# A change to a kernel

A Trainium2 kernel in Tile. Each change is traced through the code before it is run; then its result is given, and at the end why.

## The inputs

From the reference program:

~~~python
D_MODEL = 1024
BATCH = 1
SEQ = 512
DEPTH = 1
N_HEADS = 8
HEAD_DIM = 64
V_DIM = 2 * HEAD_DIM
QK_WIDTH = N_HEADS * 2 * HEAD_DIM
ATTN_WIDTH = N_HEADS * V_DIM
LRU_WIDTH = D_MODEL
LRU_BLOCKS = 8
LRU_BLOCK = LRU_WIDTH // LRU_BLOCKS
CONV_WIDTH = 4
LRU_C = 8.0
D_FF = 4 * D_MODEL
N_BUCKETS = 32
MAX_DISTANCE = 128
Q_BLOCK = 128
EPS = 1e-6
IN_WIDTH = 3 * QK_WIDTH // 2 * 0 + QK_WIDTH + QK_WIDTH + ATTN_WIDTH + 2 * LRU_WIDTH + 2 * D_MODEL
N_NSA_HEADS = 8
N_NSA_KV = 2
NSA_GROUP = N_NSA_HEADS // N_NSA_KV
N_FOX_HEADS = 8
D_NSA = N_NSA_HEADS * HEAD_DIM
D_FOX = N_FOX_HEADS * HEAD_DIM
D_MIX = D_NSA + D_FOX
D_KV = N_NSA_KV * HEAD_DIM
D_PROJ = D_NSA + 6 * D_KV + 3 * N_NSA_HEADS + 3 * D_FOX + N_FOX_HEADS
CMP_BLOCK = 32
CMP_STRIDE = 16
CMP_HIDDEN = 128
SEL_BLOCK = 64
SEL_TOPK = 16
WINDOW = 512
N_EXPERTS = 32
TOP_K = 4
D_FF_2 = D_MODEL
SWIGLU_LIMIT = 7.0
SWIGLU_ALPHA = 1.702
PLE_DIM = 256
NEG = -1e30
FORCED_SCORE = 1e9
_drawn_inputs = setup_inputs
def setup_inputs(seed=0):
    out = dict(first_inputs(seed))
    for name, value in second_inputs(seed + 1).items():
        if name != "x":
            out[name + "_2"] = value
    return out
def setup_inputs(seed=0):
    import zlib
    import numpy as np
    out = dict(_drawn_inputs(seed))
    spreads = {}
    factors = {'lambda_q1': 130.727,
     'b_rg_a': 8.0,
     'b_rg_x': 8.0,
     'ln1_2': 2.77,
     'pe_cmp_k_2': 5.148,
     'gn_nsa_2': 12.923,
     'gn_fox_2': 12.805,
     'b_router_2': 14.208,
     'b_up_2': 37.777,
     'b_down_2': 116.098,
     'ln_ple_2': 200.0,
     'ln_f_2': 22.443,
     'pe_cmp_v_2': 4.031,
     'ln2_2': 4.626}
    for name, (base, spread) in spreads.items():
        noise = np.random.default_rng([zlib.crc32(name.encode()), seed]).standard_normal(out[name].shape)
        drawn = base * np.exp(spread * noise) if base else spread * noise
        out[name] = __import__('jax').numpy.asarray(drawn.astype(out[name].dtype))
    for name, factor in factors.items():
        out[name] = (out[name] * factor).astype(out[name].dtype)
    return out
~~~

## The kernel

This version passes the check below. Parts that the changes do not touch are left out, as marked.

~~~python
import math
from contextlib import ExitStack
from functools import partial
import numpy as np
import concourse.bass as bass
import concourse.tile as tile
from concourse import mybir
from concourse.bass import ds
F32 = mybir.dt.float32
F32R = mybir.dt.float32r
BF = mybir.dt.bfloat16
I32 = mybir.dt.int32
U32 = mybir.dt.uint32
AF = mybir.ActivationFunctionType
OP = mybir.AluOpType
AX = mybir.AxisListType
# ... lines 17 to 21 left out
S, D, TB, KC = 512, 1024, 4, 8
NE, TT = 32, 128
GELU_C = 0.7978845608028654
CST = {"ident": (0, 128), "flip": (128, 128), "before": (256, 128), "ones": (384, 128),
# ... lines 26 to 28 left out
def constants():
    c = np.zeros((128, CSTW), np.float32)
    def put(name, a):
        o, n = CST[name]
        c[:, o:o + n] = np.asarray(a, np.float32).reshape(128, n)
# ... lines 34 to 62 left out
    oh = np.zeros((33, 640), np.float32)
# ... lines 64 to 69 left out
def chunks(w, cols=256):
    k, n = w.shape
    return np.ascontiguousarray(w.reshape(k // 128, 128, n // cols, cols).transpose(2, 1, 0, 3))
def lay_out(inp):
# ... lines 74 to 92 left out
    o["w_down"] = np.concatenate([chunks(a["w_down"][0][q * 1024:(q + 1) * 1024]) for q in range(4)])
    o["relb"] = np.concatenate([a["rel_bias"], np.ones((1, 8), np.float32)])
# ... lines 95 to 99 left out
    cols = [r(kc, 128), r(vc, 128), r(ks, 128), r(kw, 128)] + qn
    for j in range(4):
        cols += [r(qf + 128 * j, 128), r(kf + 128 * j, 128)]
    cols += [r(vs, 128), r(vw, 128), r(vf, 512)]
    o["w_in2"] = chunks(w2[:, np.concatenate(cols)])
    gf = np.zeros((D, 64), np.float32)
# ... lines 106 to 112 left out
    o["pe_c"] = np.concatenate([pair(a["pe_cmp_k_2"][0]), pair(a["pe_cmp_v_2"][0])], 2)
    o["w_out2"] = chunks(a["w_out_2"][0])
    o["w_r"] = chunks(a["w_router_2"][0], 32)[0]
    o["ln2c"] = rows8(a["ln2_2"][0])
    o["b_r"] = a["b_router_2"]
    o["w_up2"] = np.ascontiguousarray(
# ... lines 119 to 125 stand in the diff
    return {k: np.ascontiguousarray(v) for k, v in o.items()}
class K:
    def __init__(self, ctx, tc, a, out, dbg=None):
        self.ctx, self.tc, self.nc, self.a, self.out, self.dbg = ctx, tc, tc.nc, a, out, dbg
    def tap(self, name, ap):
        if self.dbg and name in self.dbg:
            self.nc.sync.dma_start(self.dbg[name], ap)
    def setup(self):
        tc, nc, ctx = self.tc, self.nc, self.ctx
        self.cp = ctx.enter_context(tc.tile_pool(name="cp", bufs=1))
        self.wp = ctx.enter_context(tc.tile_pool(name="wp", bufs=2))
        self.sm = ctx.enter_context(tc.tile_pool(name="sm", bufs=4))
        self.psum = ctx.enter_context(tc.tile_pool(name="ps", bufs=2, space=PSUM))
        self.dr = ctx.enter_context(tc.tile_pool(name="dr", bufs=1, space=DRAM))
        self.c = {}
        for n in ("ident", "nhalf", "flip", "ones"):
            o, w = CST[n]
            t = self.cp.tile([128, w], F32, name="c_" + n)
# ... lines 144 to 149 stand in the diff
        o, w = CST[n]
        t = pool.tile([128, w], F32, name="c_" + n)
        self.nc.scalar.dma_start(t, self.a["cst"][:, o:o + w])
        return t
    def pm(self, name, *dims):
        t = self.psum.tile([128, 512], F32, name=name)[:, :math.prod(dims)]
        if len(dims) == 1:
            return t
        ax = "abcd"[:len(dims)]
        return t.rearrange(f"p ({' '.join(ax)}) -> p {' '.join(ax)}", **dict(zip(ax, dims)))
    def load_w(self, src, to=None):
        nc = self.nc
        raw = self.wp.tile([128, 8, 256], F32, name="raw")
        nc.sync.dma_start(raw, src)
        wh, wl = to or [self.wp.tile([128, 8, 256], F32R, name=n) for n in ("wh", "wl")]
        nc.scalar.activation(wh, raw, AF.Copy)
        nc.vector.tensor_tensor(wl, raw, wh.bitcast(F32), op=OP.subtract)
        return wh, wl
    def rstd(self, ss, width):
        n = ss.shape[1]
        m = self.sm.tile([128, n], F32, name=f"rm{n}")
        self.nc.vector.tensor_scalar(m, ss, 1.0 / width, EPS, op0=OP.mult, op1=OP.add)
        r = self.sm.tile([128, n], F32, name=f"rs{n}")
        self.nc.gpsimd.tensor_tensor(r, m, self.c["nhalf"][:, :n], op=OP.pow)
        return r
    def split(self, hi, lo, src, scale=None):
        nc = self.nc
        if scale is None:
            nc.scalar.activation(hi, src, AF.Copy)
            nc.vector.tensor_tensor(lo, src, hi.bitcast(F32), op=OP.subtract)
        else:
            nc.scalar.activation(hi, src, AF.Copy, scale=scale)
            nc.vector.scalar_tensor_tensor(lo, src, scale, hi.bitcast(F32), op0=OP.mult, op1=OP.subtract)
# ... lines 183 to 185 left out
    def add_rows(self, ws, tb, act, j):
        p = self.pm("mm" if j % 2 else "lg", 256)
        self.n_mode(ws[j], tb, act, p)
        c = slice(j * 256, j * 256 + 256)
        self.nc.vector.tensor_tensor(self.x[:, tb, c], self.x[:, tb, c], p, op=OP.add)
# ... lines 191 to 194 left out
    def t_mode(self, w, m, act, ps, width=128, half=None):
        wh, wl = w
# ... lines 197 to 201 left out
    def n_mode(self, w, tb, act, ps, kc=KC):
        wh, wl = w
        ah, al = act
        c = slice(tb * 128, tb * 128 + 128)
        self.mm3(ps, [x for k in range(kc) for x in
                      ((ah[:, k, c], wh[:, k]), (ah[:, k, c], wl[:, k]), (al[:, k, c], wh[:, k]))])
    def gain(self, pool, i, bufs=1, queue=None):
# ... lines 209 to 212 left out
    def norm_rows(self, x, g, h, tb, segs=1):
        nc = self.nc
        ss = self.sm.tile([128, segs], F32, name="ss")
        w = D // segs
        for s in range(segs):
            c = slice(s * w, s * w + w)
            nc.scalar.activation(h[:, c], x[:, tb, c], AF.Square, accum_out=ss[:, s:s + 1])
        r = self.rstd(ss, w)
        for s in range(segs):
            c = slice(s * w, s * w + w)
            nc.vector.scalar_tensor_tensor(h[:, c], x[:, tb, c], r[:, s:s + 1], g[:, c], op0=OP.mult, op1=OP.mult)
        return r
# ... lines 225 to 247 left out
    def bt(self, n):
        return self.big.tile([128, KC, S], F32R, name=n)
    def xrows(self):
        return self.big.tile([128, TB, D], F32, name="b0")
    def block1(self):
        tc, nc, a = self.tc, self.nc, self.a
        hT = self.bt("b0"), self.bt("b1")
        self.rows, self.vs = {}, {}
        with tc.tile_pool(name="t0", bufs=1) as t0:
# ... lines 257 to 262 left out
                h = t0.tile([128, D], F32, name="hrow", bufs=2)
# ... lines 264 to 266 left out
        with tc.tile_pool(name="tn", bufs=2) as tn:
            self.tn = tn
            with tc.tile_pool(name="tr", bufs=2) as t1:
# ... lines 270 to 273 left out
            with tc.tile_pool(name="ta", bufs=2) as t1:
                self.attention1(t1, hT)
            with tc.tile_pool(name="tm", bufs=1) as tm:
# ... lines 277 to 283 left out
    def bias_table(self, t0):
# ... lines 285 to 295 left out
        oh = t0.tile([33, 640], F32, name="oh", bufs=1)
# ... lines 297 to 305 left out
        ws = [self.load_w(a["w_in"][j])]
# ... lines 307 to 333 left out
        rows, vs, heads = self.rows, self.vs, {}
# ... lines 335 to 350 left out
            bias = t1.tile([128, S], F32, name="bias")
# ... lines 352 to 354 left out
        late = []
# ... lines 356 to 372 left out
        for _ in fill:
# ... lines 374 to 387 left out
        pr = t0.tile([128, 64], F32, name="lprod", bufs=1)
# ... lines 389 to 395 left out
    def diff_block(self, t1, h, hh, qb, head, v):
        nc, attn, gs = self.nc, self.attn, self.gs
        q, k, bias = head
# ... lines 399 to 423 left out
        at = t1.tile([128, 4, 128], F32, name="at")
# ... lines 425 to 435 left out
        ss = self.sm.tile([128, TB], F32, name="ss4")
        nc.vector.tensor_reduce(ss, o, axis=AX.X, op=OP.add)
# ... lines 438 to 441 left out
        for tb in range(TB):
            nc.tensor.transpose(pt[:, tb], o[:, tb], self.ident)
        self.split(attn[0][:, h], attn[1][:, h], pt.rearrange("p t q -> p (t q)"), scale=gs[:, 2:3])
    def rnn(self, t1, hT):
        nc, a = self.nc, self.a
        rc = self.cp.tile([128, 8, 8], F32, name="rnn_c")
# ... lines 448 to 461 left out
        for j in range(4):
            wx = self.load_w(a["w_in"][12 + j])
            wg = self.load_w(a["w_in"][16 + j])
            for m in range(2):
# ... lines 466 to 475 left out
                for g in range(2):
                    pg = self.pm("lg", S)
# ... lines 478 to 502 left out
    def merge_part(self, j, hT):
        nc, a = self.nc, self.a
        part = self.part_a, self.part_r = self.row().rearrange("p (m t) -> p m t", m=2), [self.column(j % 2) for _ in range(2)]
# ... lines 506 to 515 left out
    def merge1(self, tm, hT):
# ... lines 517 to 533 left out
        for tb in range(TB):
            nc.scalar.dma_start(self.x[:, tb], a["x"][tb * 128:(tb + 1) * 128, :])
        ws = self.load_4(a["w_out"], ("b4", "b5"))
        self.h2 = self.bt("b2"), self.bt("b3")
        for tb in range(TB):
# ... lines 539 to 544 left out
    def mlp1(self, tm):
        nc, a = self.nc, self.a
        g = self.gain(tm, 2)
        for q in range(4):
            up = (self.bt("b4"), self.bt("b5")) if q % 2 == 0 else [tm.tile([128, KC, S], F32R, name=f"mg{i}") for i in range(2)]
            for c in range(4):
# ... lines 551 to 556 left out
                for m in range(2):
# ... lines 558 to 560 left out
                    nc.scalar.activation(r, ps[m], AF.Relu)
                    nc.vector.tensor_mul(r, r, r)
                    self.split(up[0][:, 2 * c + m], up[1][:, 2 * c + m], r)
            wd = a["w_down"][4 * q:4 * q + 4]
            if q < 3:
                for c in range(4):
                    w = self.load_w(wd[c])
                    for tb in range(TB):
                        p = self.pm("mm", 256)
                        self.n_mode(w, tb, up, p)
                        cc = slice(c * 256, c * 256 + 256)
                        nc.vector.tensor_tensor(self.x[:, tb, cc], self.x[:, tb, cc], p, op=OP.add)
                continue
            ws = self.load_4(wd, ("b4", "b5"))
            self.u = self.bt("b2"), self.bt("b3")
            for tb in range(TB):
                for j in range(4):
                    self.add_rows(ws, tb, up, j)
                h = self.row()
                self.norm_rows(self.x, g, h, tb)
                self.to_t(h, tb, *self.u)
    def block2(self):
        tc, a = self.tc, self.a
        self.acc = self.dr.tile([S + TT, D], F32, name="acc")
        self.xs = self.dr.tile([S + TT, D], F32, name="xs")
        with tc.tile_pool(name="t6", bufs=1) as t6:
            mix = self.attention2(t6, self.u)
        self.rts = ExitStack()
        self.rt = self.rts.enter_context(tc.tile_pool(name="rt", bufs=1))
        with tc.tile_pool(name="t7", bufs=1) as t7:
# ... lines 591 to 600 stand in the diff
        nc, a, tc = self.nc, self.a, self.tc
        self.o = o = self.big.tile([128, TB, D], F32, name="b1")
        qks = self.big.tile([128, 6, S], F32, name="b4")
        qn, ksw = [qks[:, i] for i in range(4)], [qks[:, 4 + i] for i in range(2)]
        vvn = self.big.tile([128, TB * D], F32, name="b5")
        vv = vvn[:, 0:TB * 768].rearrange("p (t c) -> p t c", t=TB)
        neg8 = vvn[:8, TB * 768:]
        f0, _ = CST["neg8"]
        nc.scalar.dma_start(neg8, a["cst"][:8, f0:f0 + 1024])
        dist = self.const(t6, "dist")
        qsc = self.const(t6, "qscale")
        off = [0, 128, 384, 768]
        late, heads = [], {}
        def v_chunk(i):
            w = self.load_w(a["w_in2"][8 + i])
            for t2 in range(2):
                p = self.pm("mm", 2, 256)
                for k in range(2):
                    self.n_mode(w, 2 * t2 + k, u, p[:, k])
                    if k == 0:
                        yield
                nc.scalar.activation(vv[:, 2 * t2:2 * t2 + 2, i * 256:i * 256 + 256], p, AF.Copy)
                yield
        def columns(i, done):
            w = self.load_w(a["w_in2"][i])
            for m in range(2):
                p = self.pm("mm", S)
                for half in range(2):
                    self.t_mode(w, m, u, p, half=half)
                    if half == 0:
                        yield
                done(m, p)
                yield
# ... lines 634 to 662 left out
            h = tx.tile([128, D], F32, name="hrow", bufs=2)
# ... lines 664 to 675 left out
        with tc.tile_pool(name="tf", bufs=1) as tf:
            run(v_chunk(1))
            with tc.tile_pool(name="tg", bufs=1) as tg:
# ... lines 679 to 682 left out
            def dense():
                yield from fox_qk(1)
                with tc.tile_pool(name="tk", bufs=1) as tk:
                    pkv = {}
                    yield from columns(0, pkv.__setitem__)
                    two = [fox_qk(2), self.compress(t6, tk, pkv, heads)]
# ... lines 689 to 713 left out
        with tc.tile_pool(name="tc", bufs=1) as tcp:
            self.compressed(t6, tcp, qn, *heads["c"], gate)
        with tc.tile_pool(name="tx", bufs=1) as tx:
            g = self.gain(tx, 6)
            mix = self.bt("b2"), self.bt("b3")
# ... lines 719 to 736 left out
    def map_block(self, tp, qb, q, k, bias, slope, s, pv, v, done, act=0, bank="lg"):
        nc = self.nc
        n = (qb + 1) * 128
        lg = self.pm(bank, S)
# ... lines 741 to 750 left out
        at = tp.tile([128, 4, 128], F32, name="at", bufs=3)
# ... lines 752 to 760 left out
    def gates(self, t6, tg, u):
# ... lines 762 to 764 left out
        wh = tg.tile([128, KC, 64], F32R, name="gfh")
        wl = tg.tile([128, KC, 64], F32R, name="gfl")
# ... lines 767 to 772 left out
        for tb in range(TB):
# ... lines 774 to 785 left out
        for tb in range(TB):
            nc.tensor.transpose(pc[:8, tb], z[:, tb], self.ident)
        ct = t6.tile([8, S], F32, name="ct")
        nc.vector.tensor_tensor_scan(ct, self.c["ones"][:8, 0:1].to_broadcast([8, S]), pc[:8].rearrange("p t q -> p (t q)"), 0.0, OP.mult, OP.add)
        pq = self.pm("tr", 4, 128)
        for tb in range(TB):
# ... lines 792 to 795 left out
    def compress(self, t6, tk, pkv, heads):
# ... lines 797 to 804 left out
        for i, p in sorted(pkv.items()):
            e = tk.tile([128, 16, 2, 31], F32, name="kve")
            for g in range(2):
                for par in range(2):
                    src = p[g * 64:g * 64 + 64, par:S]
                    src = bass.AP(tensor=src.tensor, offset=src.offset, ap=[list(src.ap[0]), [2, 16], [16, 31]])
                    rows = slice(par * 64, par * 64 + 64)
# ... lines 812 to 828 left out
            po = self.pm("lg", S)
# ... lines 830 to 848 left out
    def compressed(self, t6, tc, qn, kc, vc, gate):
# ... lines 850 to 855 left out
        for t2 in range(2):
# ... lines 857 to 861 left out
            lg = self.pm("lg", 2, 4, 2, 32)
            for u in range(2):
                qb = 2 * t2 + u
                for j in range(4):
                    nc.tensor.matmul(lg[:, u, j], qn[j][:, qb * 128:qb * 128 + 128], kc, start=True, stop=True)
            st = tc.tile([128, 16, 32], F32, name="cst")
            sv = st.rearrange("p (u j g) c -> p u j (g c)", u=2, j=4)
            for j in range(4):
                nc.vector.scalar_tensor_tensor(sv[:, :, j], lg[:, :, j].rearrange("p u g c -> p u (g c)"), 2.0 ** -(j + 1),
                                               cb[:, :, j].rearrange("p u g c -> p u (g c)"), op0=OP.mult, op1=OP.add)
            m = self.sm.tile([128, 16], F32, name="cmax")
            nc.vector.tensor_reduce(m, st, axis=AX.X, op=OP.max)
            nc.vector.tensor_tensor(st, st, m[:, :, None].to_broadcast([128, 16, 32]), op=OP.subtract)
            nc.scalar.activation(st, st, AF.Exp)
            s = self.sm.tile([128, 2, 4, 2], F32, name="csum")
            nc.vector.tensor_reduce(s.rearrange("p u j g -> p (u j g)"), st, axis=AX.X, op=OP.add)
# ... lines 878 to 884 left out
            for u in range(2):
                sv = st.rearrange("p (u j g) c -> p u g j c", u=2, j=4)
                rv = s.rearrange("p u j g -> p u g j")
                nc.vector.tensor_tensor(pn[:, u], sv[:, u], rv[:, u, :, :, None].to_broadcast([128, 2, 4, 32]), op=OP.mult)
            pt = self.pm("tr", 4, 128)
            for u in range(2):
                for g in range(2):
                    nc.tensor.transpose(pt[:, 2 * u + g], pn[:, u, g].rearrange("p j c -> p (j c)"), self.ident)
            at = t6.tile([128, 4, 128], F32, name="at", bufs=3)
            nc.scalar.activation(at, pt, AF.Copy)
            for u in range(2):
                po = self.pm("lg", 512)
                for g in range(2):
                    nc.tensor.matmul(po[:, g * 256:g * 256 + 256], at[:, 2 * u + g], vc[g].rearrange("p r d -> p (r d)"),
# ... lines 899 to 905 stand in the diff
        for n in range(2):
            self.fetch(n)
        with self.tc.issue_after(self.written.ins):
            for n in range(2, 4):
                self.fetch(n)
    def fetch(self, n, queue=None):
        if n < NE * 12:
            name, _, i = self.ORDER[n % 12]
            src = self.a[name][n // 12, i]
        elif n < NE * 12 + 5:
            i = n - NE * 12
            src = (self.a["w_pg"][i - 1] if i else self.a["w_ple"]).rearrange("p k f -> p (k f)")
        else:
# ... lines 919 to 940 stand in the diff
            h = mp.tile([128, 2, KC, 128], F32R, name="h")
            m["h"] = h[:, 0], h[:, 1]
            xb = mp.tile([128, 2, KC, 128], F32R, name="xb")
            m["xb"] = xb[:, 0], xb[:, 1]
            b5 = self.big.tile([128, 4, D], F32, name="b5")
            m["xg"] = [mp.tile([128, D], F32, name="xg"), b5[:, 0]]
            for i, n in enumerate(("y", "act", "actb")):
# ... lines 948 to 975 stand in the diff
                with tc.If((flags[e // 16] >> (e % 16)) & 1) as cmp:
# ... lines 977 to 984 stand in the diff
                    self.far(er, it)
        self.rts.close()
    def slot_tiles(self, mp, n):
        return {"q": mp.tile([128, 4, 6], F32, name=n + "q"), "f": mp.tile([128, 4], F32, name=n + "f"),
                "idx": mp.tile([128, 4, 1], I32, name=n + "i"), "w": mp.tile([128, 4], F32, name=n + "w")}
    def tr(self):
# ... lines 991 to 997 stand in the diff
    def scatter(self, y, sl, i):
        self.nc.gpsimd.indirect_dma_start(out=self.acc[:],
                                          out_offset=bass.IndirectOffsetOnAxis(ap=sl["idx"][:, i], axis=0), in_=y,
                                          in_offset=None, compute_op=OP.add)
    def flip(self, rows, to, h):
        p = self.tr()
        for k in range(4):
            self.nc.tensor.transpose(p[:, k], rows[:, (4 * h + k) * 128:(4 * h + k + 1) * 128], self.ident)
        self.split(to[0][:, 4 * h:4 * h + 4], to[1][:, 4 * h:4 * h + 4], p)
    def part(self, p, x, i, pair, one):
        nc = self.nc
        name, c, _ = self.ORDER[i]
# ... lines 1010 to 1030 stand in the diff
        if i < 8:
            return mm[(s + i // 2) % 4]
        return mm[(s + i % 2) % 4]
    def finish(self, e):
        nc, m = self.nc, self.m
        sl, i = m["sl"][e // 4 % 2], e % 4
        for c in range(2):
            nc.scalar.activation(m["y"][0][:, 512 * c:512 * c + 512], self.bank(e, 8 + c), AF.Copy, scale=sl["w"][:, i:i + 1])
        self.scatter(m["y"][0], sl, i)
    def expert(self, e, two):
        nc, m = self.nc, self.m
        one = m["one"][e % 2]
        x = m["x"][e % 2]
        sb = m["sl"][2]
        bb = m["bb"]
        if two:
            po = m["pos"]
            nc.vector.tensor_scalar(po, self.posm[:, :, e:e + 1], -128.0, None, op0=OP.add)
# ... lines 1049 to 1055 stand in the diff
            if i == 7:
                for h in range(2):
# ... lines 1058 to 1072 stand in the diff
                self.select(e + 1)
            if i in (3, 7):
                c = i // 4
                self.swiglu(self.bank(e, i - 3), self.bank(e, i - 1), m["act"][0][:, 512 * c:512 * c + 512])
            if i in (5, 9):
# ... lines 1078 to 1088 stand in the diff
            self.scatter(m["actb"][0], sb, 0)
    def far(self, er, it):
        nc, m, a = self.nc, self.m, self.a
        sb, jb, po, rw, one = m["sl"][2], m["jb"], m["pos"], m["rw"], m["one"][0]
# ... lines 1093 to 1099 stand in the diff
            self.flip(m["xg"][0], m["x"][0], h)
        keep = {(NE * 12 + i) % self.RAW for i in range(5)}
        free = [r for i, r in enumerate(self.raws) if i not in keep]
        for i in range(12):
# ... lines 1104 to 1111 stand in the diff
                self.flip(m["act"][0], m["h"], c)
        for c in range(2):
            nc.scalar.activation(m["y"][0][:, 512 * c:512 * c + 512], self.bank(0, 8 + c), AF.Copy, scale=sb["w"][:, 0:1])
        self.scatter(m["y"][0], sb, 0)
    def route_constants(self, t7):
        nc, a, rt = self.nc, self.a, self.rt
        self.iotab = rt.tile([128, 128], BF, name="iotab")
# ... lines 1119 to 1128 stand in the diff
        nc.scalar.dma_start(self.wr, a["w_r"])
        gc = t7.tile([128, KC], F32, name="gcol")
        nc.scalar.dma_start(gc, a["ln2c"])
        nc.vector.tensor_tensor(self.wr, self.wr, gc[:, :, None].to_broadcast([128, KC, NE]), op=OP.mult)
        self.br = t7.tile([128, NE], F32, name="br")
        s = a["b_r"]
        nc.scalar.dma_start(self.br, bass.AP(tensor=s.tensor, offset=s.offset, ap=[[0, 128], [1, NE]]))
        self.rc = {n: self.const(t7, n) for n in ("iota", "col", "before")}
        nc.vector.tensor_copy(self.iotab, self.rc["iota"])
        z = t7.tile([128, KC, 128], F32, name="xrT", bufs=2).rearrange("p k f -> p (k f)")
        nc.vector.memset(z, 0.0)
        nc.gpsimd.dma_start(self.xs[S:], z)
        nc.gpsimd.dma_start(self.acc[S:], z)
        nc.vector.tensor_copy(self.rw[:, :, :, 0], self.rc["col"][:, 0:1, None].to_broadcast([128, TB, NE]))
        for tb in range(TB):
# ... lines 1144 to 1158 stand in the diff
        xT = t7.tile([128, KC, 128], F32, name="xrT", bufs=2)
        def turn(q):
            p = self.pm("tr", 4, 128)
# ... lines 1162 to 1183 stand in the diff
        nc.vector.max_index(i8, v8, lg)
        nc.vector.tensor_copy(idf, i8)
        a4, a4w, wd, w4, sw = sm("a4", [4, NE]), sm("a4w", [4, NE]), sm("wd", [NE]), sm("w4", [4]), sm("sw", [1])
        msk, sofar = sm("msk", [NE]), self.sofar
        nc.vector.tensor_tensor(a4, self.rc["iota"][:, None, 0:NE].to_broadcast([128, 4, NE]),
                                idf[:, 0:4, None].to_broadcast([128, 4, NE]), op=OP.is_equal)
        nc.vector.tensor_reduce(msk, a4.rearrange("p j e -> p e j"), axis=AX.X, op=OP.add)
        p = self.pm("mm", NE)
# ... lines 1192 to 1237 stand in the diff
        for i in range(n):
            self.noh += 1
            oh = m["oh"][self.noh % 2]
# ... lines 1241 to 1255 stand in the diff
            tp = es.enter_context(tc.tile_pool(name="tp", bufs=1))
            pt = tp.tile([128, 2, S], F32, name="pt")
            nc.scalar.dma_start(pt, a["p_t"])
            g = self.gain(tp, 4, 2)
            g2 = self.gain(tp, 5, 2)
            ph = tp.tile([128, 2, S], F32R, name="pth")
# ... lines 1262 to 1280 stand in the diff
            self.tap("h5", x)
            row = lambda: tp.tile([128, D], F32, name="hrow", bufs=4)
            h = [row() for tb in range(TB)]
            for tb in range(TB):
                self.norm_rows(x, g, h[tb], tb)
            self.to_t(h[0], 0, *hT)
            for tb in range(TB):
                for j in range(4):
                    c = slice(256 * j, 256 * j + 256)
                    p = self.pm("mm" if j % 2 else "lg", 256)
                    self.n_mode(ws[j], tb, hT, p)
                    sg = tp.tile([128, 256], F32, name="psg", bufs=3)
                    nc.scalar.activation(sg, p, AF.Sigmoid)
                    nc.vector.tensor_mul(sg, sg, ple[:, tb, c])
                    nc.vector.tensor_tensor(x[:, tb, c], x[:, tb, c], sg, op=OP.add)
# ... lines 1296 to 1298 left out
                self.norm_rows(x, g2, y, tb)
# ... lines 1300 to 1324 left out
~~~

## The check

Each version is built for the chip and then run in the instruction-level simulator with its race detector on. The run must end, and the outputs must be finite and agree with the reference within bounds. A version can fail by a data race, a semaphore race, a deadlock, NaN or inf, wrong values, a read of memory that it has not written, or a refusal by the build. The simulator fills memory that was never written with NaN and refuses most reads of bytes that still belong to an earlier tile. Tile gives a tile its slot at its first write; tiles of one tag take their slots in the order in which the code first writes them, while other ready work may be reordered; a deadlock over slots is found when the kernel is built. The race detector takes semaphore waits and drains, with what follows from them, as order. Queue order serves between TensorE's matmuls and transposes, except in the row-tile case below; on another engine it does not order a compute instruction's write after an earlier compute instruction's read, whatever the distance. It also counts as data races, when nothing orders them, two engines on one PSUM bank and 32-partition quadrant, reads included; two matmuls from different row tiles of one tiling mode into one bank and quadrant; and two Pool instructions in which different Q7 cores both read or both write the same 16 partitions, the cores being counted from each operand's start partition. A wait on an engine's compute instruction covers its earlier compute instructions. Most reads of SBUF or PSUM bytes last written under another tensor's name are refused, padding included.

## Change 1, to the kernel above

~~~diff
--- before.py
+++ after.py
@@ -119,7 +119,8 @@
         a["w_up_2"][0].reshape(NE, 2, 4, 128, 2, 2, 512).transpose(0, 5, 4, 1, 3, 2, 6)).reshape(NE, 8, 128, 2048)
     o["w_dn2"] = np.ascontiguousarray(
         a["w_down_2"][0].reshape(NE, 2, 4, 128, 2, 512).transpose(0, 4, 1, 3, 2, 5)).reshape(NE, 4, 128, 2048)
-    o["b_ud"] = np.concatenate([a["b_up_2"][0], a["b_down_2"][0]], 1)
+    o["b_up"] = a["b_up_2"][0]
+    o["b_dn"] = a["b_down_2"][0]
     o["p_t"] = np.ascontiguousarray(a["p_2"][0, 0].T.reshape(2, 128, 512).transpose(1, 0, 2))
     o["w_ple"] = chunks(a["w_ple_2"][0], 1024)[0]
     o["w_pg"] = chunks(a["w_ple_gate_2"][0])
@@ -144,6 +145,7 @@
             nc.scalar.dma_start(t, self.a["cst"][:, o:o + w])
             self.c[n] = t
         self.ident = self.c["ident"]
+        self.m = {}
         self.bigs = ExitStack()
         self.big = self.bigs.enter_context(tc.tile_pool(name="big", bufs=1, side="right"))
     def const(self, pool, n):
@@ -591,10 +593,14 @@
             g2 = self.gain(t7, 3)
             ws = self.load_4(a["w_out2"], ("b4", "b5"))
             self.route_constants(t7)
+            for tb in range(2):
+                for j in range(2):
+                    self.add_rows(ws, tb, mix, j)
             blocks = [self.route(t7, tb, g2, ws, mix) for tb in range(TB)]
             for i in range(TB + 2):
-                for b in blocks[max(i - 2, 0):i + 1][::-1]:
+                for b in blocks[max(i - 4, 0):i + 1][::-1]:
                     next(b, None)
+            self.late = blocks
             self.moe_weights()
         self.tap("x4", self.x)
     def attention2(self, t6, u):
@@ -899,7 +905,7 @@
                                      start=True, stop=True)
                 nc.scalar.activation(self.o[:, 2 * t2 + u, 0:512], po, AF.Copy)
     ORDER = [("w_up2", c, i) for c in range(8) for i in (c,)] + [("w_dn2", 0, 0), ("w_dn2", 1, 2), ("w_dn2", 0, 1), ("w_dn2", 1, 3)]
-    RAW = 7
+    RAW, PAIRS = 9, 3
     def moe_weights(self):
         b = [self.big.tile([128, 2, 2048], F32, name=n) for n in ("b1", "b2", "b3")]
         self.raws = [t[:, i] for t in b for i in range(2)]
@@ -919,22 +925,21 @@
             return
         (queue or self.nc.sync).dma_start(self.raws[n % self.RAW], src)
     def unfold(self, n):
-        if n < NE * 12:
-            wh, wl = self.pairs[n % 4]
+        if n < NE * 12 + 3:
+            wh, wl = self.pairs[n % self.PAIRS]
             self.split(wh, wl, self.raws[n % self.RAW])
     def moe(self):
         tc, nc, a = self.tc, self.nc, self.a
         with ExitStack() as es:
             mp = es.enter_context(tc.tile_pool(name="mp", bufs=1))
-            m = self.m = {}
+            m = self.m
             m["mm"] = [self.pm(n, 512) for n in ("mm", "mm", "lg", "lg")]
             m["bb"] = [self.pm("pv", 512) for i in range(2)]
             m["tr"] = [self.pm("tr", 4, 128) for i in range(2)]
             self.ntr = 0
             self.raws.append(mp.tile([128, 2048], F32, name="raw"))
             w = lambda n: self.wp.tile([128, 2048], F32R, name=n)
-            b0 = self.big.tile([128, 2, 2048], F32R, name="b0")
-            self.pairs = [(w("wh"), w("wl")), (w("wh"), w("wl")), (w("raw"), w("raw")), (b0[:, 0], b0[:, 1])]
+            self.pairs = [(w("wh"), w("wl")), (w("wh"), w("wl")), (w("raw"), w("raw"))]
             b4 = self.big.tile([128, 4, KC, 128], F32R, name="b4")
             m["x"] = [(b4[:, 0], b4[:, 1]), (b4[:, 2], b4[:, 3])]
             self.b4 = b4
@@ -948,28 +953,38 @@
                 m[n] = [b5[:, 1 + i]]
             for n in ("g", "sg", "lin"):
                 m[n] = mp.tile([128, 512], F32, name=n)
-            m["one"] = [mp.tile([64, 128], F32R, name=f"one{i}") for i in range(2)]
+            m["one"] = [mp.tile([128, 128], F32R, name=f"one{i}") for i in range(2)]
             m["oh"] = [mp.tile([128, TB, 128], BF, name=f"oh{i}") for i in range(2)]
+            m["seven"] = mp.tile([128, 2], F32, name="seven")
+            for i, v in enumerate((7.0, float(np.float32(1.702) * np.float32(7.0)))):
+                nc.vector.memset(m["seven"][:, i:i + 1], v)
             self.noh = 0
             m["sl"] = [self.slot_tiles(mp, f"s{i}") for i in range(3)]
             m["jb"] = mp.tile([128, 1], F32, name="jb")
             m["pos"] = mp.tile([128, TB, 1], F32, name="farpos")
             m["rw"] = mp.tile([128, TB, 1, 6], BF, name="farrw")
-            put = lambda i, n: self.slots(m["sl"][0], self.posm[:, :, i:i + n], self.rw[:, :, i:i + n], i)
-            put(0, 1)
+            m["rc"] = {n: self.const(mp, n) for n in ("iota8", "ecode", "jcode")}
+            m["rk"] = mp.tile([128, 64], F32, name="rk")
+            self.slots(m["sl"][0], self.posm[:, :, 0:1], self.rw[:, :, 0:1], only=3)
             first = self.gather(m["xg"][0], m["sl"][0], 0)
-            for n in range(2):
-                self.unfold(n)
             with tc.issue_after(first.ins):
-                for n in range(4, self.RAW + 2):
+                for n in range(4, 7):
                     self.fetch(n, nc.gpsimd)
-            self.select(0)
-            put(1, 3)
-            self.overflow(mp, m["g"], m["lin"])
+            self.overflow(mp)
+            while self.late:
+                self.late = [b for b in self.late if next(b, 0) != 0]
+            b0 = self.big.tile([128, 2, 2048], F32, name="b0")
+            self.raws += [b0[:, i] for i in range(2)]
+            with tc.issue_after(first.ins):
+                for n in range(7, self.RAW + 2):
+                    if n >= self.RAW:
+                        self.unfold(n - self.RAW)
+                    self.fetch(n, nc.gpsimd)
             flags = [nc.values_load(self.ovi[0:1, 17 + i:18 + i], min_val=0, max_val=65535,
                                     skip_runtime_bounds_check_because="sixteen bits") for i in range(2)]
             nfar = nc.values_load(self.ovi[0:1, 16:17], min_val=0, max_val=8,
                                   skip_runtime_bounds_check_because="at most 8 tiles of 128 beyond 256 rows of an expert")
+            self.select(0)
             for h in range(2):
                 self.flip(m["xg"][0], m["x"][0], h)
             for e in range(NE):
@@ -977,8 +992,10 @@
                     self.expert(e, True)
                 with cmp.Else():
                     self.expert(e, False)
+            self.unfold(NE * 12 + 2)
             self.finish(NE - 1)
             with tc.If(nfar > 0):
+                self.beyond()
                 with tc.For_i(0, nfar, 1) as it:
                     er = nc.values_load(self.ovi[0:1, ds(it, 1)], engines=(mybir.EngineType.SP, mybir.EngineType.DVE),
                                         min_val=0, max_val=NE - 1, skip_runtime_bounds_check_because="an expert's number")
@@ -991,7 +1008,7 @@
         self.ntr += 1
         return self.m["tr"][self.ntr % 2]
     def select(self, e):
-        self.nc.vector.tensor_copy(self.m["one"][e % 2], self.eye2[:, e:e + 1].to_broadcast([64, 128]))
+        self.nc.vector.tensor_copy(self.m["one"][e % 2], self.eye2[:, e:e + 1].to_broadcast([128, 128]))
     def gather(self, to, sl, i):
         return self.nc.gpsimd.indirect_dma_start(out=to, out_offset=None, in_=self.xs[:],
                                                  in_offset=bass.IndirectOffsetOnAxis(ap=sl["idx"][:, i], axis=0))
@@ -1010,21 +1027,23 @@
         if name == "w_up2":
             kh, col = c % 2, D * (c // 2 % 2) + 512 * (c // 4)
         else:
-            kh, col = (i - 8) // 2, 2 * D + 512 * c
-        if kh == 0:
-            nc.tensor.matmul(p, one, self.bud[:, col:col + 512], start=True, stop=False)
+            kh = (i - 8) // 2
+        up = name == "w_up2"
+        if up and kh == 0:
+            r = slice(64 * (col // D), 64 * (col // D) + 64)
+            nc.tensor.matmul(p, one[r], self.bup[r, col % D:col % D + 512], start=True, stop=False)
         wh, wl = [t.rearrange("p (k f) -> p k f", k=4) for t in pair]
         for k in range(4):
             kk = 4 * kh + k
-            nc.tensor.matmul(p, x[0][:, kk], wh[:, k], start=False, stop=False)
+            nc.tensor.matmul(p, x[0][:, kk], wh[:, k], start=not up and kk == 0, stop=False)
             nc.tensor.matmul(p, x[0][:, kk], wl[:, k], start=False, stop=False)
             nc.tensor.matmul(p, x[1][:, kk], wh[:, k], start=False, stop=(kk == KC - 1))
     def swiglu(self, pg, pl, act):
         nc, m = self.nc, self.m
-        nc.vector.tensor_scalar(m["g"], pg, 7.0, None, op0=OP.min)
-        nc.scalar.activation(m["sg"], m["g"], AF.Sigmoid, scale=1.702)
+        nc.scalar.activation(m["sg"], pg, AF.Relu, scale=-1.0, bias=m["seven"][:, 0:1])
+        nc.scalar.activation(m["sg"], m["sg"], AF.Sigmoid, scale=-1.702, bias=m["seven"][:, 1:2])
+        nc.vector.scalar_tensor_tensor(m["g"], pg, 7.0, m["sg"], op0=OP.min, op1=OP.mult)
         nc.vector.tensor_scalar(m["lin"], pl, -7.0, 7.0, op0=OP.max, op1=OP.min)
-        nc.vector.tensor_tensor(m["g"], m["g"], m["sg"], op=OP.mult)
         nc.vector.scalar_tensor_tensor(act, m["lin"], 1.0, m["g"], op0=OP.add, op1=OP.mult)
     def bank(self, e, i):
         mm, s = self.m["mm"], 2 * (e % 2)
@@ -1049,7 +1068,7 @@
             self.slots(sb, po, self.rw[:, :, e:e + 1])
             self.gather(m["actb"][0], sb, 0)
         def second(i):
-            self.part(bb[i // 2 % 2] if i < 8 else bb[i % 2], m["xb"], i, self.pairs[(e * 12 + i) % 4], one)
+            self.part(bb[i // 2 % 2] if i < 8 else bb[i % 2], m["xb"], i, self.pairs[(e * 12 + i) % self.PAIRS], one)
             if i in (3, 7):
                 c = i // 4
                 self.swiglu(bb[0], bb[1], m["actb"][0][:, 512 * c:512 * c + 512])
@@ -1058,15 +1077,15 @@
                     self.flip(m["actb"][0], m["xb"], h)
         for i in range(12):
             n = e * 12 + i
-            if two and i > 1:
-                second(i - 2)
+            if two and i > 0:
+                second(i - 1)
             self.unfold(n + 2)
             self.fetch(n + 2 + self.RAW)
-            self.part(self.bank(e, i), x if i < 8 else m["h"], i, self.pairs[n % 4], one)
+            self.part(self.bank(e, i), x if i < 8 else m["h"], i, self.pairs[n % self.PAIRS], one)
             if i == 0 and e:
                 self.finish(e - 1)
-            if i == 1 and e % 4 == 3 and e + 1 < NE:
-                g = slice(e + 1, e + 5)
+            if i == 1 and (e == 0 or e % 4 == 3 and e + 1 < NE):
+                g = slice(e + 1, e + 5) if e else slice(0, 4)
                 self.slots(m["sl"][(e + 1) // 4 % 2], self.posm[:, :, g], self.rw[:, :, g])
             if i == 2 and e + 1 < NE:
                 self.gather(m["xg"][(e + 1) % 2], m["sl"][(e + 1) // 4 % 2], (e + 1) % 4)
@@ -1078,11 +1097,10 @@
                 self.flip(m["act"][0], m["h"], i // 8)
             if i in (6, 8) and e + 1 < NE:
                 self.flip(m["xg"][(e + 1) % 2], m["x"][(e + 1) % 2], (i - 6) // 2)
-            if two and i == 1:
+            if two and i == 0:
                 for h in range(2):
                     self.flip(m["actb"][0], m["xb"], h)
         if two:
-            second(10)
             second(11)
             for c in range(2):
                 nc.scalar.activation(m["actb"][0][:, 512 * c:512 * c + 512], bb[c], AF.Copy, scale=sb["w"][:, 0:1])
@@ -1093,7 +1111,7 @@
         nc.vector.tensor_copy(jb, self.ovf[:, ds(it + 8, 1)])
         nc.vector.tensor_scalar(po, self.posm[:, :, ds(er, 1)], jb, None, op0=OP.subtract)
         nc.vector.tensor_copy(rw, self.rw[:, :, ds(er, 1), :])
-        nc.vector.tensor_copy(one, self.eye2[:, ds(er, 1)].to_broadcast([64, 128]))
+        nc.vector.tensor_copy(one, self.eye2[:, ds(er, 1)].to_broadcast([128, 128]))
         self.slots(sb, po, rw)
         self.gather(m["xg"][0], sb, 0)
         for h in range(2):
@@ -1104,8 +1122,8 @@
             name, _, k = self.ORDER[i]
             raw = free[i % len(free)]
             nc.sync.dma_start(raw, a[name][ds(er, 1), k].rearrange("a p f -> p (a f)"))
-            self.split(*self.pairs[i % 4], raw)
-            self.part(self.bank(0, i), m["x"][0] if i < 8 else m["h"], i, self.pairs[i % 4], one)
+            self.split(*self.pairs[i % self.PAIRS], raw)
+            self.part(self.bank(0, i), m["x"][0] if i < 8 else m["h"], i, self.pairs[i % self.PAIRS], one)
             if i in (3, 7):
                 c = i // 4
                 self.swiglu(self.bank(0, i - 3), self.bank(0, i - 1), m["act"][0][:, 512 * c:512 * c + 512])
@@ -1119,10 +1137,10 @@
         self.posm = rt.tile([128, TB, NE], F32, name="posm")
         self.rw = rt.tile([128, TB, NE, 6], BF, name="rwt")
         self.slotc = self.const(rt, "slot")
-        self.eye2 = rt.tile([64, 32], F32, name="eye2")
-        o, _ = CST["eye2"]
-        nc.scalar.dma_start(self.eye2, a["cst"][:64, o:o + 32])
-        self.bud = rt.tile([64, 3 * D], F32R, name="bud")
+        self.eye2 = self.const(rt, "eye2")
+        self.bup = rt.tile([128, D], F32R, name="bup")
+        self.bdn = rt.tile([96, D], F32R, name="bdn")
+        self.w3 = rt.tile([128, TB, 3, NE], F32R, name="w3")
         self.ovf = rt.tile([128, 19], F32, name="ovf")
         self.ovi = rt.tile([128, 19], I32, name="ovi")
         self.wr = t7.tile([128, KC, NE], F32, name="wr")
@@ -1144,15 +1162,17 @@
             nc.vector.memset(self.rw[:, tb, :, 1], float(tb * 128))
         nc.vector.memset(self.rw[:, :, :, 2], 1.0)
         self.sofar = rt.tile([128, TB, NE], F32, name="sofar")
-        for i in range(3):
-            b = t7.tile([64, D], F32, name="braw")
-            for h in range(2):
-                nc.scalar.dma_start(b[32 * h:32 * h + 32], a["b_ud"][:, i * D:(i + 1) * D])
-            c = slice(i * D, (i + 1) * D)
-            nc.scalar.activation(self.bud[:, c], b, AF.Copy)
+        for to, name, cols in ((self.bup, "b_up", (0, 0, D, D)), (self.bdn, "b_dn", (0, 0, 0))):
+            n = 32 * len(cols)
+            b = t7.tile([128, D], F32, name="braw")
+            for i, c in enumerate(cols):
+                nc.scalar.dma_start(b[32 * i:32 * i + 32], a[name][:, c:c + D])
+            nc.scalar.activation(to, b[:n], AF.Copy)
             t = t7.tile([128, KC, 128], F32, name="xrT", bufs=2).rearrange("p k f -> p (k f)")
-            nc.vector.tensor_copy(t[32:64], self.bud.bitcast(F32)[32:64, c])
-            nc.vector.tensor_tensor(self.bud[32:64, c], b[32:64], t[32:64], op=OP.subtract)
+            for i in (1, 3) if n == 128 else (2,):
+                r = slice(32 * i, 32 * i + 32)
+                nc.vector.tensor_copy(t[r], to.bitcast(F32)[r])
+                nc.vector.tensor_tensor(to[r], b[r], t[r], op=OP.subtract)
     def route(self, t7, tb, g, ws, mix):
         nc, a, x = self.nc, self.a, self.x
         rows = slice(tb * 128, tb * 128 + 128)
@@ -1162,22 +1182,28 @@
             for k in range(4):
                 nc.tensor.transpose(p[:, k], x[:, tb, (4 * q + k) * 128:(4 * q + k + 1) * 128], self.ident)
             nc.scalar.activation(xT[:, 4 * q:4 * q + 4], p, AF.Copy)
+        h = t7.tile([128, D], F32, name="hrow", bufs=2)
+        ss = self.sm.tile([128, 4], F32, name="ss4")
         for j in range(4):
-            self.add_rows(ws, tb, mix, j)
+            if tb > 1 or j > 1:
+                self.add_rows(ws, tb, mix, j)
+            c = slice(j * 256, j * 256 + 256)
+            nc.scalar.activation(h[:, c], x[:, tb, c], AF.Square, accum_out=ss[:, j:j + 1])
             if j == 2:
                 turn(0)
         turn(1)
-        nc.scalar.dma_start(self.acc[rows, :], x[:, tb])
-        h = t7.tile([128, D], F32, name="hrow", bufs=2)
-        r = self.norm_rows(x, g, h, tb)
-        self.written = nc.sync.dma_start(self.xs[rows, :], h)
+        s1 = self.sm.tile([128, 1], F32, name="ss1")
+        nc.vector.tensor_reduce(s1, ss, axis=AX.X, op=OP.add)
+        r = self.rstd(s1, D)
         yield
         p = self.pm("mm", NE)
         for k in range(KC):
             nc.tensor.matmul(p, xT[:, k], self.wr[:, k], start=(k == 0), stop=(k == KC - 1))
-        sm = lambda n, shape, dt=F32: t7.tile([128, *shape], dt, name=n)
+        sm = lambda n, shape, dt=F32: self.rt.tile([128, *shape], dt, name=n)
         lg = sm("rlg", [NE])
         nc.vector.scalar_tensor_tensor(lg, p, r, self.br, op0=OP.mult, op1=OP.add)
+        nc.vector.scalar_tensor_tensor(h, x[:, tb], r, g, op0=OP.mult, op1=OP.mult)
+        self.written = nc.sync.dma_start(self.xs[rows, :], h)
         yield
         v8, i8, idf = sm("v8", [8]), sm("i8", [8], U32), sm("idf", [8])
         nc.vector.max(v8, lg)
@@ -1192,46 +1218,68 @@
         if tb:
             nc.tensor.matmul(p, self.c["ones"], sofar[:, tb - 1], start=True, stop=False)
         nc.tensor.matmul(p, self.rc["before"], msk, start=(tb == 0), stop=True)
+        nc.vector.scalar_tensor_tensor(self.posm[:, tb], p, 1.0, msk, op0=OP.add, op1=OP.mult)
+        nc.vector.tensor_scalar(self.posm[:, tb], self.posm[:, tb], -1.0, None, op0=OP.add)
+        if tb:
+            nc.vector.tensor_tensor(sofar[:, tb], sofar[:, tb - 1], msk, op=OP.add)
+        else:
+            nc.vector.tensor_copy(sofar[:, 0], msk)
+        yield
         nc.vector.tensor_scalar(w4, v8[:, 0:4], v8[:, 0:1], None, op0=OP.subtract)
         nc.scalar.activation(w4, w4, AF.Exp, accum_out=sw)
         nc.vector.reciprocal(sw, sw)
         nc.vector.tensor_scalar(w4, w4, sw, None, op0=OP.mult)
         nc.vector.tensor_tensor(a4w, a4, w4[:, :, None].to_broadcast([128, 4, NE]), op=OP.mult)
         nc.vector.tensor_reduce(wd, a4w.rearrange("p j e -> p e j"), axis=AX.X, op=OP.add)
+        w3 = self.w3[:, tb]
+        for i in (0, 2):
+            nc.scalar.activation(w3[:, i], wd, AF.Copy)
+        nc.vector.tensor_tensor(w3[:, 1], wd, w3[:, 0].bitcast(F32), op=OP.subtract)
         for i in range(3):
             nc.vector.tensor_copy(self.rw[:, tb, :, 3 + i], wd)
             if i < 2:
                 nc.vector.tensor_tensor(wd, wd, self.rw[:, tb, :, 3 + i], op=OP.subtract)
-        nc.vector.scalar_tensor_tensor(self.posm[:, tb], p, 1.0, msk, op0=OP.add, op1=OP.mult)
-        nc.vector.tensor_scalar(self.posm[:, tb], self.posm[:, tb], -1.0, None, op0=OP.add)
-        if tb:
-            nc.vector.tensor_tensor(sofar[:, tb], sofar[:, tb - 1], msk, op=OP.add)
-        else:
-            nc.vector.tensor_copy(sofar[:, 0], msk)
-    def overflow(self, mp, eq, t):
+        yield
+        p = self.tr() if self.m else self.pm("tr", 4, 128)
+        nc.tensor.transpose(p[:96, 0], w3.bitcast(F32).rearrange("p a e -> p (a e)"), self.ident)
+        wT = self.rt.tile([96, 128], F32R, name="wT", bufs=2)
+        nc.scalar.activation(wT, p[:96, 0], AF.Copy)
+        for c in range(2):
+            cc = slice(512 * c, 512 * c + 512)
+            p = self.m["bb"][c] if self.m else self.pm("lg", 512)
+            nc.tensor.matmul(p, wT, self.bdn[:, cc], start=True, stop=True)
+            nc.vector.tensor_tensor(x[:, tb, cc], x[:, tb, cc], p, op=OP.add)
+        nc.scalar.dma_start(self.acc[rows, :], x[:, tb])
+    def overflow(self, mp):
         nc, ones = self.nc, self.c["ones"]
-        rc = {n: self.const(mp, n) for n in ("iota8", "ecode", "jcode", "pow")}
+        o, _ = CST["pow"]
+        po = mp.tile([128, 32], F32, name="c_pow")
+        nc.scalar.dma_start(po, self.a["cst"][:, o:o + 32])
         p = self.tr().rearrange("p a b -> p (a b)")
         nc.tensor.matmul(p[:, :NE], ones, self.sofar[:, TB - 1], start=True, stop=True)
-        ov = mp.tile([128, 3, NE], F32, name="ov")
+        ov = self.m["ov"] = mp.tile([128, 3, NE], F32, name="ov")
         for j in range(3):
             nc.vector.tensor_scalar(ov[:, j], p[:, :NE], 128.0 * (j + 1), None, op0=OP.is_gt)
-        nc.vector.tensor_mul(ov[:, 0], ov[:, 0], rc["pow"])
+        nc.vector.tensor_mul(ov[:, 0], ov[:, 0], po)
         nc.vector.tensor_reduce(self.ovf[:, 17:19], ov[:, 0].rearrange("p (a e) -> p a e", a=2), axis=AX.X, op=OP.add)
-        ovv = ov[:, 1:3].rearrange("p j e -> p (j e)")
-        rk = mp.tile([128, 64], F32, name="rk")
+        nc.vector.tensor_reduce(self.ovf[:, 16:17], ov[:, 1:3].rearrange("p j e -> p (j e)"), axis=AX.X, op=OP.add)
+        nc.vector.tensor_copy(self.ovi[:, 16:19], self.ovf[:, 16:19])
+    def beyond(self):
+        nc, m, ones = self.nc, self.m, self.c["ones"]
+        rc = m["rc"]
+        ovv = m["ov"][:, 1:3].rearrange("p j e -> p (j e)")
+        rk = m["rk"]
         nc.vector.tensor_tensor_scan(rk, ones[:, 0:64], ovv, 0.0, OP.mult, OP.add)
-        nc.vector.tensor_copy(self.ovf[:, 16:17], rk[:, 63:64])
         nc.vector.tensor_tensor(rk, rk, ovv, op=OP.mult)
         nc.vector.tensor_scalar(rk, rk, -1.0, None, op0=OP.add)
-        eq, t = [v.rearrange("p (a b) -> p a b", a=8) for v in (eq, t)]
+        eq, t = [m[n].rearrange("p (a b) -> p a b", a=8) for n in ("g", "lin")]
         nc.vector.tensor_tensor(eq, rc["iota8"][:, :, None].to_broadcast([128, 8, 64]),
                                 rk[:, None, :].to_broadcast([128, 8, 64]), op=OP.is_equal)
         for i, n in enumerate(("ecode", "jcode")):
             nc.vector.tensor_tensor(t, eq, rc[n][:, None, :].to_broadcast([128, 8, 64]), op=OP.mult)
             nc.vector.tensor_reduce(self.ovf[:, 8 * i:8 * i + 8], t, axis=AX.X, op=OP.add)
-        nc.vector.tensor_copy(self.ovi, self.ovf)
-    def slots(self, to, pos, rw, at=0):
+        nc.vector.tensor_copy(self.ovi[:, 0:16], self.ovf[:, 0:16])
+    def slots(self, to, pos, rw, at=0, only=6):
         nc, m = self.nc, self.m
         n = pos.shape[2]
         p = self.tr().rearrange("p a b -> p (a b)")
@@ -1241,15 +1289,16 @@
             for tb in range(TB):
                 nc.vector.tensor_scalar(oh[:, tb], self.iotab, pos[:, tb, i:i + 1], None, op0=OP.is_equal)
             for tb in range(TB):
-                nc.tensor.matmul(p[:, 6 * i:6 * i + 6], oh[:, tb], rw[:, tb, i], start=(tb == 0), stop=(tb == TB - 1))
+                nc.tensor.matmul(p[:, 6 * i:6 * i + only], oh[:, tb], rw[:, tb, i, 0:only], start=(tb == 0), stop=(tb == TB - 1))
         c = slice(at, at + n)
         q = to["q"][:, c]
-        nc.vector.tensor_copy(q.rearrange("p a b -> p (a b)"), p[:, :6 * n])
+        nc.vector.tensor_copy(q[:, :, 0:only], p[:, :6 * n].rearrange("p (a b) -> p a b", b=6)[:, :, 0:only])
         nc.vector.tensor_scalar(q[:, :, 2], q[:, :, 2], -1.0, 1.0, op0=OP.mult, op1=OP.add)
         nc.vector.tensor_tensor(q[:, :, 2], q[:, :, 2], self.slotc[:, :n], op=OP.mult)
         nc.vector.tensor_reduce(to["f"][:, c], q[:, :, 0:3], axis=AX.X, op=OP.add)
         nc.vector.tensor_copy(to["idx"][:, c, 0], to["f"][:, c])
-        nc.vector.tensor_reduce(to["w"][:, c], q[:, :, 3:6], axis=AX.X, op=OP.add)
+        if only == 6:
+            nc.vector.tensor_reduce(to["w"][:, c], q[:, :, 3:6], axis=AX.X, op=OP.add)
     def tail(self):
         tc, nc, a = self.tc, self.nc, self.a
         with ExitStack() as es:
@@ -1262,19 +1311,20 @@
             pl = tp.tile([128, 2, S], F32R, name="ptl")
             self.split(ph, pl, pt)
             n = NE * 12
-            pairs = [tuple(self.b4[:, 2 * i:2 * i + 2].rearrange("p a k f -> p (a k f)") for i in range(2))] + self.pairs
-            for i in range(5):
-                self.split(*pairs[i], self.raws[(n + i) % self.RAW])
+            more = [tp.tile([128, 2048], F32R, name=f"wg{i}") for i in range(2)]
+            pairs = self.pairs + [more, self.pairs[0]]
+            self.split(*more, self.raws[(n + 3) % self.RAW])
+            ple = self.big.tile([128, TB, D], F32, name="b0")
             wh, wl = [t.rearrange("p (k f) -> p k f", k=2) for t in pairs[0]]
-            ws = [[t.rearrange("p (k f) -> p k f", k=8) for t in pr] for pr in pairs[1:]]
-            ple = self.big.tile([128, TB, D], F32, name="b5")
             for tb in range(TB):
                 for c in range(2):
-                    p = self.pm("mm", 512)
+                    p = self.pm("mm" if c else "lg", 512)
                     cc = slice(512 * c, 512 * c + 512)
                     self.n_mode((wh[:, :, cc], wl[:, :, cc]), tb, (ph, pl), p, kc=2)
                     nc.scalar.activation(ple[:, tb, cc], p, AF.Copy)
-            x = self.big.tile([128, TB, D], F32, name="b1")
+            self.split(*pairs[0], self.raws[(n + 4) % self.RAW])
+            ws = [[t.rearrange("p (k f) -> p k f", k=8) for t in pr] for pr in pairs[1:]]
+            x = self.big.tile([128, TB, D], F32, name="b4")
             hT = self.bt("b2"), self.bt("b3")
             for tb in range(TB):
                 nc.sync.dma_start(x[:, tb], self.acc[tb * 128:(tb + 1) * 128, :])
~~~

### Trace

1. Hunks in order.
- Host: `b_ud` becomes `b_up`, `b_dn`.
- `setup`: `self.m = {}`.
- `block2`: early `add_rows` for tb 0,1, j 0,1; window `i - 4`; unfinished generators go to `self.late`.
- `RAW, PAIRS = 9, 3`; `unfold` runs to `NE * 12 + 3`.
- `moe`: b0 becomes two raw slots, `one` is [128,128], `seven` is new, first `slots` has `only=3`, late blocks drain, fetches 7 to 10.
- After the experts: `unfold(NE*12+2)`, `beyond()`.
- `part`: up bias by row half, no down bias. `swiglu` reordered.
- `expert`: `second(i - 1)`, slots also at e=0. `far`: modulo `PAIRS`.
- `route_constants`: `bup`, `bdn`, `w3`. `route`: five stages, small tiles in `rt`.
- `overflow` split in two; `slots` has `only`; `tail` has new weight and buffer places.

2. Generator schedule. There are four yields, so stages A to E. i=0: b0 A. i=3: b3 A, b2 B, b1 C, b0 D. i=4: b3 B, b2 C, b1 D, b0 E. i=5: b3 C, b2 D, b1 E. Left: b2 E, b3 D, b3 E. In the drain `next(b, 0) != 0` keeps a yielded None and drops an exhausted generator: pass one drops b0, b1, b2 (after E) and keeps b3 (after D); pass two runs b3 E. All stages run exactly once.

3. Could one-slot tags deadlock? `v8` and `a4` are written in C and read in D, and b1 C precedes b0 D in code. b1's first `v8` write waits for b0 D. b0 D needs only b0's C results plus `w4`, `a4w`, `wd`, `sw`, whose previous holder is an earlier D; nothing in it needs b1. Likewise b2 B's `rlg` waits for b1 C's `max_index`, which precedes b1's PSUM use. An `mm` bank held by b2 B leaves the other for b1 C, and releasing `rlg` needs no bank. No cycle is formed. D and E read only `rt`, `sm`, `cp` and `big`, so closing t7 strands nothing.

4. First gather before b3 D: is `rw[..., 3:6]` read unwritten? `rw[:, tb, i, 0:only]` reads columns 0 to 2, written in `route_constants`; the PSUM copy takes 0:3 and the weight reduce is skipped. `posm` of tb 3 comes from b3 C. Weights arrive from `slots` at e=0, i=1, and `finish(0)` runs at e=1. `gather` for expert 1 comes at i=2, after idx columns 0:4 are written. Closed.

5. Down bias. `w3` holds hi, lo, hi; transposed it gives 96 rows. `bdn` holds hi, hi, lo, since only i=2 is subtracted. The matmul sums hi·hi + lo·hi + hi·lo, and `wd` is zero for unchosen experts. `acc` rows are written after the addition. Down matmuls now start with `not up and kk == 0`, so the accumulation still begins with a start. PSUM output is 512 fp32, one bank.

6. Up bias. `one[64:128]` with `bup[64:128]` is a K=64 row tile at 64. Do two 64-row tiles meet in one bank? Expert 0 (s=0): i=0 bank 0 row 0, i=2 bank 1 row 64, i=4 bank 2 row 0, i=6 bank 3 row 64. Expert 1 (s=2): banks 2, 3, 0, 1 with rows 0, 64, 0, 64. Even banks always take row 0, odd ones row 64; `bb[0]` and `bb[1]` follow suit. The K=128 matmuls are another mode. `eye2` rows 64 to 127 come from lines left out; the `put` helper reshapes a constant to 128 rows, but the contents cannot be read.

7. `swiglu`: relu(7-g), then sigmoid(-1.702·relu + 11.914) equals sigmoid(1.702·min(g,7)). `seven` is memset before use. The Trainium skill's PSUM page says VectorE and ScalarE collide on a bank even when both read; the DVE read needs `sg` from the second ACT instruction, after the PSUM read, so that pair is ordered.

8. Raw ring. Fetches 0 to 6 fill raws 0 to 6 (6 is the mp tile), 7 and 8 the b0 halves. Then unfold(0), fetch(9) into raw 0; unfold(1), fetch(10) into raw 1; in the loop unfold(n+2), fetch(n+11), the same index mod 9. b0 is first written after the last reads of `x` by the `acc` DMAs; those do not wait on any weight. Closed.

9. Pair ring with `two`. At i, `second(i-1)` reads pair (n-1)%3 and then `unfold(n+2)` writes (n+2)%3, the same pair, in that code order. The last unfolds at i=10 and 11 write pairs 0 and 1, while `second(11)` reads pair 2. `xb` is filled at i=0 before `second(0)`, and refilled only in `second(7)`. A WAR that Tile tracks.

10. Tail. 384, 385, 386 (raws 6, 7, 8) are in pairs 0, 1, 2; 387 and 388 are in raws 0 and 1, halves of b1, untouched by x in b4 and ple in b0. `more` takes 387; pair 0 takes 388 after the ple matmuls read it. `ws` is then pairs 1, 2, `more`, 0: gate chunks 0 to 3. Correct on the ordinary path.

11. Far path: do pairs survive it? `self.unfold(NE * 12 + 2)` precedes the If, and `far` does `self.split(*self.pairs[i % self.PAIRS], raw)`, overwriting all three. `keep` protects only the raws. Nothing unfolds 384 to 386 again, so with `nfar > 0` ple and two gate chunks would be expert weights. That needs an expert with more than 256 of 512 tokens. Mean load is 512·4/32 = 64; the router bias factor 14.208 skews it by an unknown amount. A fault conditional on data.

12. `beyond`: `ovi[:, 0:16]` is written before the loop's loads; `nfar` and flags come from columns 16:19, written in `overflow`. `rc`, `rk`, `ov` are live in mp. Closed.

13. Space. `bud` took 12288 bytes per partition; `bup`, `bdn` and `w3` take 9728, with a few KiB of small tiles moved into `rt`. `tail` gains 16384 in `more`, after mp and rt are closed; the visible tp items come to about 56 KiB, near what mp and rt held. The full sum cannot be formed.

14. Weighing. No certain fault was found. The conditional one is step 11, giving wrong values if the far loop runs; hidden `eye2` rows would show the same way. The riskiest new access that closes is the pair overwrite under `two`, closed by `second(i - 1)` standing before `self.unfold(n + 2)`. The forecast is a pass, with wrong values the main alternative.

Verdict before the run: it passes the check (chance of passing: 69 in 100).

### Result

The version passed the check.

## Why change 1 passed

A near version deadlocked:

~~~text
DeadlockException: Deadlock detected!
Tile tr_12063 (needed by I-12064, InstMatmult from kernel.py::1243) is waiting for a slot of tag 'tr' (without tag= or offset=, a tile's tag is its name) of pool 'ps' (bufs=2); all of that tag's slots are held by tr_11987, tr_11988.
Tile b0_12099 (needed by I-12100, InstDMACopy from kernel.py::925) is waiting for a slot of tag 'b0' (without tag= or offset=, a tile's tag is its name) of pool 'big' (bufs=1); all of that tag's slots are held by b0_4479.
If the tiles on a line above must be live at the same time, raise bufs= for their tag or give some of them another tag.
  line 1370, in kernel: with tile.TileContext(nc) as tc, ExitStack() as ctx:
~~~

From that version to this one:

~~~diff
--- before.py
+++ after.py
@@ -146,4 +146,5 @@
             self.c[n] = t
         self.ident = self.c["ident"]
+        self.m = {}
         self.bigs = ExitStack()
         self.big = self.bigs.enter_context(tc.tile_pool(name="big", bufs=1, side="right"))
@@ -932,5 +933,5 @@
         with ExitStack() as es:
             mp = es.enter_context(tc.tile_pool(name="mp", bufs=1))
-            m = self.m = {}
+            m = self.m
             m["mm"] = [self.pm(n, 512) for n in ("mm", "mm", "lg", "lg")]
             m["bb"] = [self.pm("pv", 512) for i in range(2)]
@@ -1240,5 +1241,5 @@
                 nc.vector.tensor_tensor(wd, wd, self.rw[:, tb, :, 3 + i], op=OP.subtract)
         yield
-        p = self.pm("tr", 4, 128)
+        p = self.tr() if self.m else self.pm("tr", 4, 128)
         nc.tensor.transpose(p[:96, 0], w3.bitcast(F32).rearrange("p a e -> p (a e)"), self.ident)
         wT = self.rt.tile([96, 128], F32R, name="wT", bufs=2)
@@ -1246,5 +1247,5 @@
         for c in range(2):
             cc = slice(512 * c, 512 * c + 512)
-            p = self.pm("lg", 512)
+            p = self.m["bb"][c] if self.m else self.pm("lg", 512)
             nc.tensor.matmul(p, wT, self.bdn[:, cc], start=True, stop=True)
             nc.vector.tensor_tensor(x[:, tb, cc], x[:, tb, cc], p, op=OP.add)
~~~

The easiest place to break was stage E of blocks 2 and 3. Two sweeps of `while self.late:` run it inside `moe`, after `m["tr"] = [self.pm("tr", 4, 128) for i in range(2)]` has taken both slots of that tag (first writes in `slots` and `overflow`) for the rest of the experts. PSUM tags have two slots.

`p = self.tr() if self.m else self.pm("tr", 4, 128)` reuses a tile that `moe` already owns, and `self.m["bb"][c]` does so for the matmuls. `self.m = {}` in `setup` keeps blocks 0 and 1, whose stage E ran earlier, on fresh tiles.

The near version asked for a new tile: `tr_12063` waited while `tr_11987` and `tr_11988`, likely the pair of `m["tr"]`, held both slots. Their last uses are later flips, behind expert weights. Weights need the `b0` raws, and `b0_12099` waited on `b0_4479`, likely `x`, which the stuck stage E still had to read. That closes the cycle. The message does not name the `lg` request, whose matmul reads `wT`, copied from the stuck transpose; the `lg` tiles of `m["mm"]` are first written in expert 0, after the sweeps, so by the slot rule they hold no slot yet (not run alone). The rule, from the message and the check's slot rule: a tile waits while all slots of its tag are held.

On a chip. No chip run of this version is shown, and a pass in the simulator leaves that open.

The trace in hindsight. The forecast was right, but the deciding line was never examined. Step 2 counted correctly that block 2's E and block 3's D and E remain for `moe`. Step 3 is false: "D and E read only `rt`, `sm`, `cp` and `big`". E also writes and reads PSUM, one `tr` tile and two `bb` banks inside `moe`, and the `tr` slots decide the case. Step 14 accordingly named another access as riskiest.

Left-out lines or a guess: step 6 (contents of `eye2`), step 13 (space). The pass settles the build's space and the `eye2` rows, within the check's bounds. Step 11's conditional fault is in the passing version: `far` overwrites pairs unfolded before it, and no printed line restores them; it needs `nfar > 0`, which no run is shown to have reached.

To carry over. When a change defers part of a generator into a later phase, check each tile the deferred part requests against the slots of that tag which the later phase already holds, and whether their release depends on the deferred work.
